# A change to a kernel

A Trainium2 kernel in raw Bass for eight cores. Each change is traced through the code before it is run; then its result is given, and at the end why.

## The reference

~~~python
import math
import jax, jax.numpy as jnp
from jax import lax
import numpy as np
D_MODEL = 1024
BATCH = 2
SEQ = 8192
DEPTH = 1
MIX_WIDTH = D_MODEL
HEAD_DIM = 64
ATTN_WIDTH = MIX_WIDTH // 2
CONV_DIM = MIX_WIDTH - ATTN_WIDTH
N_Q_HEADS = ATTN_WIDTH // HEAD_DIM
N_KV_HEADS = 2
GQA_GROUP = N_Q_HEADS // N_KV_HEADS
KV_WIDTH = N_KV_HEADS * HEAD_DIM
N_CONV_GROUPS = CONV_DIM // HEAD_DIM
WINDOW = 128
BLOCK = 128
CONV_WIDTH = 3
NUM_BUCKETS = 32
MAX_DISTANCE = 128
D_FF = 2816
EPS = 1e-6
IN_SPLITS = (ATTN_WIDTH, ATTN_WIDTH + KV_WIDTH, ATTN_WIDTH + 2 * KV_WIDTH,
             ATTN_WIDTH + 2 * KV_WIDTH + CONV_DIM,
             ATTN_WIDTH + 2 * KV_WIDTH + 2 * CONV_DIM)
IN_COLS = ATTN_WIDTH + 2 * KV_WIDTH + 3 * CONV_DIM
kernel_name = "hymba_swa_sink_shortconv_macaron_t5bias"
def rms_norm(x, g):
    x32 = x.astype(jnp.float32)
    inv = lax.rsqrt(jnp.mean(x32 * x32, axis=-1, keepdims=True) + EPS)
    return (x32 * inv * g.astype(jnp.float32)).astype(x.dtype)
def swiglu(h, w_gate, w_up, w_down):
    return (jax.nn.silu(h @ w_gate) * (h @ w_up)) @ w_down
def t5_causal_bucket(dist):
    n = jnp.maximum(dist, 0)
    max_exact = NUM_BUCKETS // 2
    large = max_exact + (jnp.log(jnp.maximum(n, 1).astype(jnp.float32) / max_exact)
                         / math.log(MAX_DISTANCE / max_exact)
                         * (NUM_BUCKETS - max_exact)).astype(jnp.int32)
    large = jnp.minimum(large, NUM_BUCKETS - 1)
    return jnp.where(n < max_exact, n, large)
def band(t):
    pad = [(0, 0)] * t.ndim
    pad[1] = (1, 0)
    prev = jnp.pad(t, pad)[:, :-1]
    return jnp.concatenate([prev, t], axis=2)
def sliding_window_sink_attention(q, k, v, sinks, rel_table):
    b, s, _ = q.shape
    nb = s // BLOCK
    qb = q.reshape(b, nb, BLOCK, N_KV_HEADS, GQA_GROUP, HEAD_DIM).astype(jnp.float32)
    kb = band(k.reshape(b, nb, BLOCK, N_KV_HEADS, HEAD_DIM)).astype(jnp.float32)
    vb = band(v.reshape(b, nb, BLOCK, N_KV_HEADS, HEAD_DIM)).astype(jnp.float32)
    scores = jnp.einsum('bnqhgd,bnjhd->bnhgqj', qb, kb) * (HEAD_DIM ** -0.5)
    qi = jnp.arange(BLOCK, dtype=jnp.int32)[:, None]
    kj = jnp.arange(2 * BLOCK, dtype=jnp.int32)[None, :]
    dist = qi + BLOCK - kj
    bias = rel_table.astype(jnp.float32)[t5_causal_bucket(dist)]
    bias = bias.transpose(2, 0, 1).reshape(N_KV_HEADS, GQA_GROUP, BLOCK, 2 * BLOCK)
    key_abs = (jnp.arange(nb, dtype=jnp.int32)[:, None] * BLOCK
               + jnp.arange(2 * BLOCK, dtype=jnp.int32)[None, :] - BLOCK)
    valid = ((dist >= 0) & (dist < WINDOW))[None, :, :] & (key_abs >= 0)[:, None, :]
    valid = valid[None, :, None, None, :, :]
    scores = jnp.where(valid, scores + bias, -jnp.inf)
    sink = sinks.astype(jnp.float32).reshape(N_KV_HEADS, GQA_GROUP)[:, :, None, None]
    m = jnp.maximum(jnp.max(scores, axis=-1, keepdims=True), sink)
    p = jnp.exp(scores - m)
    denom = jnp.sum(p, axis=-1, keepdims=True) + jnp.exp(sink - m)
    out = jnp.einsum('bnhgqj,bnjhd->bnqhgd', p / denom, vb)
    return out.reshape(b, s, ATTN_WIDTH).astype(q.dtype)
def causal_short_conv(u, w):
    return lax.conv_general_dilated(
        u, w[:, None, :].astype(u.dtype), window_strides=(1,),
        padding=[(CONV_WIDTH - 1, 0)], dimension_numbers=('NWC', 'WIO', 'NWC'),
        feature_group_count=u.shape[-1])
def setup_inputs(seed: int = 0) -> dict:
    key = jax.random.key(seed)
    ks = jax.random.split(key, 20)
    f32 = jnp.float32
    def nrm(k, shape, scale):
        return jax.random.normal(k, shape, f32) * scale
    def gain(k, shape):
        return 1.0 + 0.02 * jax.random.normal(k, shape, f32)
    L = DEPTH
    return {
        "x": nrm(ks[0], (BATCH, SEQ, D_MODEL), 1.0),
        "rel_bias_table": nrm(ks[1], (NUM_BUCKETS, N_Q_HEADS), 0.5),
        "ffn1_norm": gain(ks[2], (L, D_MODEL)),
        "ffn1_w_gate": nrm(ks[3], (L, D_MODEL, D_FF), D_MODEL ** -0.5),
        "ffn1_w_up": nrm(ks[4], (L, D_MODEL, D_FF), D_MODEL ** -0.5),
        "ffn1_w_down": nrm(ks[5], (L, D_FF, D_MODEL), D_FF ** -0.5),
        "mix_norm": gain(ks[6], (L, D_MODEL)),
        "w_in": nrm(ks[7], (L, D_MODEL, IN_COLS), D_MODEL ** -0.5),
        "conv_w": nrm(ks[8], (L, CONV_WIDTH, CONV_DIM), CONV_WIDTH ** -0.5),
        "attn_sinks": nrm(ks[9], (L, N_Q_HEADS), 0.5),
        "attn_out_norm": gain(ks[10], (L, ATTN_WIDTH)),
        "conv_out_norm": gain(ks[11], (L, CONV_DIM)),
        "w_out": nrm(ks[12], (L, MIX_WIDTH, D_MODEL), MIX_WIDTH ** -0.5),
        "ffn2_norm": gain(ks[13], (L, D_MODEL)),
        "ffn2_w_gate": nrm(ks[14], (L, D_MODEL, D_FF), D_MODEL ** -0.5),
        "ffn2_w_up": nrm(ks[15], (L, D_MODEL, D_FF), D_MODEL ** -0.5),
        "ffn2_w_down": nrm(ks[16], (L, D_FF, D_MODEL), D_FF ** -0.5),
        "final_norm": gain(ks[17], (D_MODEL,)),
    }
def reference(x, rel_bias_table, ffn1_norm, ffn1_w_gate, ffn1_w_up, ffn1_w_down,
              mix_norm, w_in, conv_w, attn_sinks, attn_out_norm, conv_out_norm,
              w_out, ffn2_norm, ffn2_w_gate, ffn2_w_up, ffn2_w_down, final_norm):
    for l in range(DEPTH):
        x = x + 0.5 * swiglu(rms_norm(x, ffn1_norm[l]), ffn1_w_gate[l], ffn1_w_up[l], ffn1_w_down[l])
        h = rms_norm(x, mix_norm[l])
        z = h @ w_in[l]
        q, k, v, u, gate_b, gate_c = jnp.split(z, IN_SPLITS, axis=-1)
        attn = sliding_window_sink_attention(q, k, v, attn_sinks[l], rel_bias_table)
        conv = gate_b * causal_short_conv(gate_c * u, conv_w[l])
        mixed = jnp.concatenate([rms_norm(attn, attn_out_norm[l]),
                                 rms_norm(conv, conv_out_norm[l])], axis=-1)
        x = x + mixed @ w_out[l]
        x = x + 0.5 * swiglu(rms_norm(x, ffn2_norm[l]), ffn2_w_gate[l], ffn2_w_up[l], ffn2_w_down[l])
    return rms_norm(x, final_norm)
~~~

## The kernel

This version passes the check below. Parts that the changes do not touch are left out, as marked.

~~~python
import math
import numpy as np
import concourse.bass as bass
import concourse.mybir as mybir
from concourse.bass_utils import run_bass_kernel_spmd
from contextlib import ExitStack
F32 = mybir.dt.float32
BF16 = mybir.dt.bfloat16
AF = mybir.ActivationFunctionType
ALU = mybir.AluOpType
D = 1024
DFF = 2816
# ... lines 13 to 27 left out
def ffn_entries(tag):
    out = []
    for p in range(NPAIR):
        out.append((tag + "g", p))
        out.append((tag + "u", p))
    for n in list(range(9, 12)) + list(range(12)):
        out.append((tag + "d", n))
# ... lines 35 to 42 left out
class Sched:
# ... lines 44 to 59 left out
    def op(self, eng, fn, reads=(), writes=(), dma=None, extra=()):
        E = self.engs[eng]
        rk, wk = set(), set()
        for v in reads:
            rk.update(v)
        for v in writes:
            wk.update(v)
        need = list(extra)
        for k in rk | wk:
            r = self.R(k)
            if r.w is not None:
                need.append(r.w)
        for k in wk:
            need.extend(self.R(k).r.values())
        if dma is not None:
            dma["count"] += 16
            tok = (dma["sem"], dma["count"], None)
        else:
            E["count"] += 1
            tok = (E["sem"], E["count"], eng)
        mx = {}
        for (sem, val, src) in need:
            if src == "pe" and eng == "pe" and dma is None:
                continue
            k = id(sem)
            if k not in mx or mx[k][1] < val:
                mx[k] = (sem, val)
        waits = []
        for k, (sem, val) in mx.items():
            if E["waited"].get(k, 0) >= val:
                continue
            E["waited"][k] = val
            waits.append((sem, val))
        E["ops"].append((waits, fn, tok))
        sid = id(tok[0])
        for k in rk:
            self.R(k).r[sid] = tok
        for k in wk:
            r = self.R(k)
            r.w = tok
            r.r = {}
        return tok
    def emit(self, block, final_waits=()):
        def runner(name):
            def body(e):
# ... lines 105 to 109 left out
                if name == "sp":
                    for (sem, val, _) in final_waits:
# ... lines 112 to 119 left out
class Ten:
# ... lines 121 to 123 left out
    def k(self, *idx):
        key = tuple((i.start, i.stop) if isinstance(i, slice) else i for i in idx)
        got = self.memo.get(key)
        if got is None:
            off = np.zeros((1,), np.int64)
            dims = list(self.shape[1:])
            full = list(idx) + [slice(None)] * (len(dims) - len(idx))
            for d, i in zip(dims, full):
                if isinstance(i, slice):
                    ar = np.arange(i.start or 0, d if i.stop is None else i.stop)
                else:
                    ar = np.array([i])
                off = (off[:, None] * d + ar[None, :]).reshape(-1)
            lo = self.addr + off * self.isz
            got = self.memo[key] = frozenset(np.unique(lo // BLK).tolist()) | frozenset(np.unique((lo + self.isz - 1) // BLK).tolist())
        return got
# ... lines 140 to 144 left out
        self.at = 16512
# ... lines 146 to 160 left out
def build_program():
# ... lines 162 to 177 left out
    with ExitStack() as es:
# ... lines 179 to 194 left out
        for i in range(2):
            rden.append(M.take(es, "rden%d_sb" % i, [128, 8, 1], F32))
# ... lines 197 to 199 left out
        def overlay(*makers):
# ... lines 201 to 208 left out
            es.enter_context(nc.sbuf_tensor("ov%d" % at0, [128, size // 4], F32))
# ... lines 210 to 232 left out
        def mk_a_mix(e):
# ... lines 234 to 238 left out
            ns["pT"] = M.take(e, "pT_sb", [128, 2, 4, 512], BF16)
# ... lines 240 to 269 left out
        cuT, vaug, uS, bS, pT = ns["cuT"], ns["vaug"], ns["uS"], ns["bS"], ns["pT"]
        B, atmp, anf, anb = ns["B"], ns["atmp"], ns["anf"], ns["anb"]
        xh, identf, hsl = ns["xh"], ns["identf"], ns["hsl"]
        psall = es.enter_context(nc.psum_tensor("psall", [128, 8, 512], F32))
        ps = [psall[:, i, :] for i in range(8)]
        def PB(*b):
            return frozenset(("ps", i) for i in b)
        S = Sched(nc, es)
# ... lines 278 to 290 left out
        def w_issue():
            while st_["issued"] < NE and st_["issued"] < st_["released"] + NSLOT:
# ... lines 293 to 295 left out
                if kind == "m":
# ... lines 297 to 299 left out
                    kk = w.k(slice(0, 2 * nch))
                else:
# ... lines 302 to 304 left out
                    kk = w.k(slice(0, 4), slice(0, c))
# ... lines 306 to 311 left out
        def release(k):
            for _ in range(k):
# ... lines 314 to 320 left out
        def w_add(n, o, i0, i1, op):
            w, c = W[n % NSLOT], w_cols(n)
            S.op("dve", lambda e: e.tensor_tensor(out=w[:, o, 0:c], in0=w[:, i0, 0:c], in1=w[:, i1, 0:c], op=op),
                 reads=[w.k(i0, slice(0, c)), w.k(i1, slice(0, c))], writes=[w.k(o, slice(0, c))])
# ... lines 325 to 334 left out
        def later(tag, fn):
            bg.append((tag, fn))
        def drain(k=1):
            for _ in range(k):
                if bg:
                    bg.pop(0)[1]()
        def flush():
            while bg:
                bg.pop(0)[1]()
        low = []
        def drain_low(k):
            for _ in range(k):
                if low:
                    low.pop(0)()
        def need(tag):
            while any(t == tag for t, _ in bg):
                bg.pop(0)[1]()
# ... lines 352 to 374 left out
        def rstd_of(b, n, scale, r):
            S.op("act", lambda e: e.activation(out=ps[b][:, 0:n], in_=ps[b][:, 0:n], func=AF.Ln, scale=scale, bias=epst[:, 0:1]),
                 reads=[PB(b), epst.k()], writes=[PB(b)])
            S.op("act", lambda e: e.activation(out=r[:, 0:n], in_=ps[b][:, 0:n], func=AF.Exp, scale=-0.5),
# ... lines 379 to 417 left out
        def put(o, ok, src, sk, scale=1.0):
            S.op("act", lambda e: e.activation(out=o, in_=src, func=AF.Copy, scale=scale), reads=[sk], writes=[ok])
# ... lines 420 to 430 left out
        jobs, pend = [], []
# ... lines 432 to 434 left out
        def sq_step(n):
            for _ in range(n):
                if jobs and len(pend) < NSQ:
                    job = jobs.pop(0)
# ... lines 439 to 442 left out
                    pend.append((job, q, now[0]))
        def flush_pend(age=0):
            while pend and now[0] - pend[0][2] >= min(age, pend[0][0][7]):
                (x, kc, t, b, start, stop, done, _), q, _ = pend.pop(0)
# ... lines 447 to 450 left out
        def all_jobs():
            while jobs or pend:
# ... lines 453 to 461 left out
        def ffn(st, tag, x, lead, lead_mid, between, has_halo, pre_jobs, after_mm, done0, done1, low_hook):
# ... lines 463 to 579 left out
            def halo_gu(j, ng, nu):
# ... lines 581 to 592 left out
                S.op("pe", mm, reads=[wg.k(slice(0, 4)), wu.k(slice(0, 4)), hh.k()], writes=[PB(b)])
                S.op("act", lambda e: e.activation(out=hsl[:], in_=ps[b][:, 0:256], func=AF.Silu), reads=[PB(b)], writes=[hsl.k()])
                S.op("dve", lambda e: e.tensor_tensor(out=ah[:, 2 * j:2 * j + 2, :].rearrange("p a b -> p (a b)"), in0=ps[b][:, 256:512],
                                                      in1=hsl[:], op=ALU.mult),
                     reads=[PB(b), hsl.k()], writes=[ah.k(slice(2 * j, 2 * j + 2))])
# ... lines 598 to 602 left out
            def row(o, t, now_=True):
                c = rcount[t]
                rcount[t] += 1
                jobs.append((x, o, t, 6 + t, c == 0, c == 7, (done0, done1)[t] if c == 7 else None, 2))
# ... lines 607 to 647 left out
            def dget(k):
                while len(dn) < 3 * k + 3:
                    dn.append(consume((tag + "d", ([9, 10, 11] + list(range(12)))[len(dn)])))
# ... lines 651 to 655 left out
            def t_sum(o, a_, b_, lo, hi):
                def ap(v):
                    return T[:, TI[v[1]], lo:hi, :] if v[0] == "t" else A[:, lo:hi, BQ[v[1]], :]
                def ke(v):
                    return T.k(TI[v[1]], slice(lo, hi)) if v[0] == "t" else A.k(slice(lo, hi), BQ[v[1]])
# ... lines 661 to 667 left out
            def plain_jg(k, t, jg, mid=None):
                n = dget(k)[jg]
                w = W[n % NSLOT]
                for o in (3, 7):
# ... lines 672 to 678 left out
                    S.op("pe", mm, reads=[w.k(2 * (o // 4) + fh, slice(0, NJ[jg] * 128)) for fh in range(2)]
# ... lines 680 to 687 left out
            def dprod(dp, P, start, then=None):
# ... lines 689 to 693 left out
                for jg in range(3):
# ... lines 695 to 711 left out
                    S.op("pe", mm, reads=[w.k(wi, slice(0, NJ[jg] * 128))] + [rk(j) for j in js(jg)], writes=[PB(b)])
# ... lines 713 to 719 left out
            def down_halo(k, dp, b):
# ... lines 721 to 730 left out
                S.op("pe", mm, reads=[W[n % NSLOT].k(slice(0, 4), slice(0, NJ[jg] * 128)) for jg, n in enumerate(ns_)] + [ah.k()], writes=[PB(b)])
# ... lines 732 to 738 left out
            jobs.extend(pre_jobs)
# ... lines 740 to 797 left out
        def mixer(st, x, norm_t1, done0, done1):
# ... lines 799 to 817 left out
            def wchunk(n, c):
                w = W[n % NSLOT]
                flat = w[:].rearrange("p a b -> p (a b)")
                return (lambda kc: flat[:, c * 1024 + kc * 128:c * 1024 + (kc + 1) * 128]), w.k(slice(2 * c, 2 * c + 2))
            def proj(wc, t, bank, c0=0, n=None, rows=None):
                n = width(t) if n is None else n
                need(("h", t))
                wf, wk = wc
                for kcs in ((0, 1, 2, 3), (4, 5, 6, 7)):
                    def mm(e, kcs=kcs):
                        for kc in kcs:
                            inst = e.matmul(ps[bank][:, 0:n], lhsT=wf(kc), rhs=h_ap(kc, t, c0, c0 + n), start=(kc == 0), stop=(kc == 7))
                        return inst
                    S.op("pe", mm, reads=[h_k(kc, t) for kc in kcs] + [wk], writes=[PB(bank)])
            def cp(eng, o, ok, i, ik):
                if eng == "act":
                    S.op("act", lambda e: e.activation(out=o, in_=i, func=AF.Copy), reads=[ik], writes=[ok])
                else:
                    S.op(eng, lambda e: e.tensor_copy(out=o, in_=i), reads=[ik], writes=[ok])
            S.op("pool", lambda e: e.memset(vaug[:], 1.0), writes=[vaug.k()])
            if st == 0:
                def halo_cols(e):
                    e.tensor_copy(out=vaug[:, 0, 0, 64:65], in_=halo[:, 0:1])
                    return e.tensor_copy(out=vaug[:, 0, 1, 64:65], in_=halo[:, 0:1])
                S.op("pool", halo_cols, reads=[halo.k()], writes=[vaug.k(0)])
            else:
                cp("pool", kT[:, 0:128], kT.k(slice(0, 128)), kprev[:], kprev.k())
                cp("pool", vaug[:, 0], vaug.k(0), vprev[:], vprev.k())
                cp("pool", cuT[:, :, 0:2], cuT.k(slice(None), slice(0, 2)), cuprev[:, :, 0:2], cuprev.k())
            n0 = consume(("m", 0))
            n1 = consume(("m", 1))
            c_k, c_v = wchunk(n0, 0), wchunk(n0, 1)
            c_q = [wchunk(n0, 2), wchunk(n1, 0), wchunk(n1, 1), wchunk(n1, 2)]
            def kv(t):
                n = width(t)
                lb0 = 0 if t == "h" else 1 + 4 * t
                nb = n // 128
                b = bankS()
                proj(c_k, t, b)
                cp("act", kT[:, lb0 * 128:lb0 * 128 + n], kT.k(slice(lb0 * 128, lb0 * 128 + n)), ps[b][:, 0:n], PB(b))
                b2 = bankS()
                def mmv(e):
                    for j in range(nb):
                        for kc in range(8):
                            inst = e.matmul(ps[b2][:, j * 128:(j + 1) * 128], lhsT=h_ap(kc, t, j * 128, (j + 1) * 128),
                                            rhs=c_v[0](kc), start=(kc == 0), stop=(kc == 7))
                    return inst
                S.op("pe", mmv, reads=hall(t) + [c_v[1]], writes=[PB(b2)])
                S.op("dve", lambda e: e.tensor_copy(out=vaug[:, lb0:lb0 + nb, :, 0:64],
                                                    in_=ps[b2][:, 0:nb * 128].rearrange("p (b k d) -> p b k d", b=nb, k=2, d=64)),
                     reads=[PB(b2), vaug.k(slice(lb0, lb0 + nb))], writes=[vaug.k(slice(lb0, lb0 + nb))])
            def qs(t):
                for c in range(4):
                    b = bankS()
                    proj(c_q[c], t, b)
                    cp("act", qT[:, c, t * 512:(t + 1) * 512], qT.k(c, slice(t * 512, (t + 1) * 512)), ps[b], PB(b))
                    drain(2)
            kv(0)
            norm_t1()
            qs(0)
            for jc in range(2):
                S.op("dve", lambda e, jc=jc: e.scalar_tensor_tensor(out=B[:, jc, :], in0=eb[:, jc, :], scalar=8.0, in1=mk[:, jc, :],
                                                                    op0=ALU.mult, op1=ALU.add),
                     reads=[eb.k(jc), mk.k(jc)], writes=[B.k(jc)])
            if st == 0:
                kv("h")
            kv(1)
            qs(1)
            release(2)
            cwide = [False]
            def cbank(pool):
                if cwide[0]:
                    return bank6()
                return bankM()
            ub_ = [0, 0]
            def conv_uc(i, t, cs):
                ub = ub_[0]
                ub_[0] ^= 1
                b1 = cbank("M")
                c0, n = (126, 2) if t == "h" else (0, 512)
# ... lines 898 to 903 stand in the diff
                S.op("dve", lambda e: e.tensor_tensor(out=cuT[:, i, d0:d0 + n], in0=ps[b2][:, 0:n], in1=uS[:, ub, 0:n], op=ALU.mult),
                     reads=[PB(b2), uS.k(ub)], writes=[cuT.k(i, slice(d0, d0 + n))])
            def conv_by(i, t, cs):
                bb = ub_[1]
                ub_[1] ^= 1
# ... lines 909 to 914 stand in the diff
                        c0 = t * 512 + r
                        inst = e.matmul(ps[by], lhsT=diag[:, i * 3 + r, :], rhs=cuT[:, i, c0:c0 + 512], start=(r == 0), stop=(r == 2))
                    return inst
                S.op("pe", mmy, reads=[diag.k(slice(3 * i, 3 * i + 3)), cuT.k(i, slice(t * 512, t * 512 + 514))], writes=[PB(by)])
                S.op("dve", lambda e: e.tensor_tensor(out=conv[:, i, t * 512:(t + 1) * 512], in0=ps[by], in1=bS[:, bb, :], op=ALU.mult),
                     reads=[PB(by), bS.k(bb)], writes=[conv.k(i, slice(t * 512, (t + 1) * 512))])
            def tsl(t):
                return slice(t * 512, (t + 1) * 512)
            def conv_norm_A(t):
                S.op("act", lambda e: e.activation(out=hq[:, t], in_=conv[:, :, tsl(t)], func=AF.Square),
                     reads=[conv.k(slice(None), tsl(t))], writes=[hq.k(t)])
            def conv_norm_B(t):
                b = bankN()
                def mmn(e):
                    for i in range(4):
                        inst = e.matmul(ps[b], lhsT=ones[:], rhs=hq[:, t, i, :], start=(i == 0), stop=(i == 3))
                    return inst
                S.op("pe", mmn, reads=[hq.k(t), ones.k()], writes=[PB(b)])
                r = next_rs()
                rstd_of(b, 512, 1.0 / 512, r)
                for i in range(4):
                    S.op("dve", lambda e, i=i: e.scalar_tensor_tensor(
                        out=mix[:, 4 + i, tsl(t)], in0=conv[:, i, tsl(t)], scalar=gains[:, G_CONVN + i:G_CONVN + i + 1], in1=r[:],
                        op0=ALU.mult, op1=ALU.mult),
                        reads=[conv.k(i, tsl(t)), r.k(), gains.k()], writes=[mix.k(4 + i, tsl(t))])
            if st == 0:
# ... lines 941 to 946 stand in the diff
                    att_n[0] += 1
                pb = pbs[lb]
                q0 = lb * 128
                ba = 2 * jc
                kcol = (lb + jc) * 128
                def mms(e):
                    for kv_ in range(2):
                        inst = e.matmul(ps[ba + kv_].rearrange("p (c q) -> p c q", c=4), lhsT=kT[kv_ * 64:(kv_ + 1) * 64, kcol:kcol + 128],
                                        rhs=qT[kv_ * 64:(kv_ + 1) * 64, 0:4, q0:q0 + 128], start=True, stop=True)
                    return inst
                S.op("pe", mms, reads=[kT.k(slice(kcol, kcol + 128)), qT.k(slice(None), slice(q0, q0 + 128))], writes=[PB(ba, ba + 1)])
# ... lines 958 to 966 stand in the diff
                    def mmpv(e, kv_=kv_):
                        for c in range(4):
                            for jc in range(2):
                                inst = e.matmul(ps[6 + kv_][:, c * 65:(c + 1) * 65],
                                                lhsT=pT[:, pb, jc * 2 + kv_, c * 128:(c + 1) * 128],
                                                rhs=vaug[:, lb + jc, kv_, 0:65], start=(jc == 0), stop=(jc == 1))
                        return inst
                    S.op("pe", mmpv, reads=[pT.k(pb), vaug.k(slice(lb, lb + 2))], writes=[PB(6 + kv_)])
                rd = rden[pb]
                def dens(e):
                    for kv_ in range(2):
                        den = ps[6 + kv_][:, 0:260].rearrange("p (c e) -> p c e", e=65)[:, :, 64:65]
                        inst = e.tensor_tensor(out=rd[:, kv_ * 4:(kv_ + 1) * 4, 0:1], in0=den, in1=esink[:, kv_ * 4:(kv_ + 1) * 4, 0:1], op=ALU.add)
                    return inst
                S.op("dve", dens, reads=[PB(6, 7), esink.k()], writes=[rd.k()])
                S.op("dve", lambda e: e.reciprocal(out=rd[:, :, 0:1], in_=rd[:, :, 0:1]), reads=[rd.k()], writes=[rd.k()])
                def normz(e):
                    for kv_ in range(2):
                        pvv = ps[6 + kv_][:, 0:260].rearrange("p (c e) -> p c e", e=65)[:, :, 0:64]
                        inst = e.tensor_tensor(
                            out=atmp[:, pb, kv_ * 256:(kv_ + 1) * 256].rearrange("p (c d) -> p c d", d=64),
                            in0=pvv, in1=rd[:, kv_ * 4:(kv_ + 1) * 4, 0:1].broadcast_to([128, 4, 64]), op=ALU.mult)
                    return inst
                S.op("dve", normz, reads=[PB(6, 7), rd.k()], writes=[atmp.k(pb)])
                s_ = sm[pb]
                S.op("act", lambda e: e.activation(out=anf[:, pb, :], in_=atmp[:, pb, :], func=AF.Square, accum_out=s_[:, 0:1]),
                     reads=[atmp.k(pb)], writes=[anf.k(pb), s_.k()])
                S.op("act", lambda e: e.activation(out=s_[:, 1:2], in_=s_[:, 0:1], func=AF.Ln, scale=1.0 / 512, bias=epst[:, 0:1]),
                     reads=[s_.k(), epst.k()], writes=[s_.k()])
                S.op("act", lambda e: e.activation(out=s_[:, 2:3], in_=s_[:, 1:2], func=AF.Exp, scale=-0.5), reads=[s_.k()], writes=[s_.k()])
            def att_N(lb):
                pb = pbs[lb]
                s_ = sm[pb]
                S.op("dve", lambda e: e.scalar_tensor_tensor(
                    out=anb[:, pb, :], in0=atmp[:, pb, :], scalar=s_[:, 2:3], in1=gattn[:], op0=ALU.mult, op1=ALU.mult),
                    reads=[atmp.k(pb), s_.k(), gattn.k()], writes=[anb.k(pb)])
            def att_C(lb):
                pb = pbs[lb]
                q0 = lb * 128
                b = bankM()
                def mmt(e):
                    for c in range(4):
                        inst = e.matmul(ps[b][:, c * 128:(c + 1) * 128], lhsT=anb[:, pb, c * 128:(c + 1) * 128], rhs=identb[:],
                                        start=True, stop=True)
                    return inst
                S.op("pe", mmt, reads=[anb.k(pb), identb.k()], writes=[PB(b)])
                S.op("dve", lambda e: e.tensor_copy(out=mix[:, 0:4, q0:q0 + 128], in_=ps[b].rearrange("p (c q) -> p c q", c=4)),
                     reads=[PB(b)], writes=[mix.k(slice(0, 4), slice(q0, q0 + 128))])
            units = []
            cs_ = {}
            def u_uc(i, t, first):
                if first:
                    n = consume(("m", 2 + i))
                    cs_[i] = [wchunk(n, c) for c in range(3)]
                    if st == 0:
                        conv_uc(i, "h", cs_[i])
                conv_uc(i, t, cs_[i])
            def u_by(i, t, last):
                conv_by(i, t, cs_[i])
                if i == 3:
                    conv_norm_A(t)
                if last:
                    release(1)
            for i in range(4):
                for t in range(2):
                    units.append(lambda i=i, t=t: u_uc(i, t, t == 0))
                for t in range(2):
                    units.append(lambda i=i, t=t: u_by(i, t, t == 1))
            nb_ = 8
            nsteps = nb_ + 2
            ncu = len(units)
            for step in range(nsteps):
                todo = ((step + 1) * ncu) // nsteps - (step * ncu) // nsteps
                if step < nb_:
# ... lines 1041 to 1061 stand in the diff
            oc = [wchunk(on[o // 3], o % 3) for o in range(8)]
            wb = [0]
            wst = {}
            def wout_half(t, o, half):
                if half == 0:
                    wst[(t, o)] = wb[0]
                    wb[0] = (wb[0] + 1) % 6
                b = wst[(t, o)]
                for kcs in ((range(4),) if half == 0 else (range(4, 6), range(6, 8))):
                    def mmo(e, kcs=kcs):
                        for kc in kcs:
                            inst = e.matmul(ps[b], lhsT=oc[o][0](kc), rhs=mix[:, kc, tsl(t)], start=(kc == 0), stop=(kc == 7))
                        return inst
                    S.op("pe", mmo, reads=[mix.k(kc, tsl(t)) for kc in kcs] + [oc[o][1]], writes=[PB(b)])
# ... lines 1076 to 1082 stand in the diff
                tick()
            def wout(t, o):
                wout_half(t, o, 0)
                wout_half(t, o, 1)
            for o in range(0, 3):
                wout_half(0, o, 0)
            conv_norm_B(0)
            for o in range(3, 6):
                wout_half(0, o, 0)
            conv_norm_B(1)
            if st == 0:
                cp("pool", kprev[:], kprev.k(), kT[:, 1024:1152], kT.k(slice(1024, 1152)))
                cp("pool", vprev[:], vprev.k(), vaug[:, 8], vaug.k(8))
                cp("pool", cuprev[:, :, 0:2], cuprev.k(), cuT[:, :, 1024:1026], cuT.k(slice(None), slice(1024, 1026)))
            for o in range(0, 6):
                wout_half(0, o, 1)
                row_flush()
            for o in range(6, 8):
                wout(0, o)
                row_flush()
            for o in range(8):
                wout(1, o)
                row_flush()
                if o >= 1:
                    drain(2)
                if o in (2, 5, 7):
                    release(1)
                if o == 2:
                    n = st_["consumed"]
                    w_sums(n)
                    w_sums(n + 1)
        def load(dst, src, sem, wk, eng="sp", extra=()):
            return S.op(eng, lambda e: e.dma_start(out=dst, in_=src), writes=[wk], dma=sem, extra=extra)
        x0, x1 = X
        toks = []
        load(gains[:, 0:NGCOL], gains_d, su["gains"], gains.k(), "act")
        for t in range(2):
            for i in range(4):
                toks.append(load(x0[:, t, 2 * i:2 * i + 2, :].rearrange("p a b -> p (a b)"), x_d[0, t][:, i * 1024:(i + 1) * 1024],
                                 xsem[4 * t + i], x0.k(t, slice(2 * i, 2 * i + 2)), "act" if t == 0 and i % 2 == 1 else "sp"))
        S.op("pool", lambda e: e.memset(ones[:], 1.0), writes=[ones.k()])
        S.op("pool", lambda e: e.memset(epst[:], EPS), writes=[epst.k()])
        S.op("act", lambda e: e.activation(out=sm[0][:, 8:9], in_=epst[:, 0:1], func=AF.Ln), reads=[epst.k()], writes=[sm[0].k()])
        gates[0] = [toks[5]]
        w_issue()
        load(xh[:].rearrange("p a b -> p (a b)"), xh_d, su["xh"], xh.k(), "sp", [(wsem[1]["sem"], 16, None)])
        load(identf[:], ident_d, su["ident"], identf.k(), "sp")
        load(gattn[:], gattn_d, su["gattn"], gattn.k(), "sp")
        load(esink[:, :, 0], sinks_d, su["sinks"], esink.k(), "sp")
        load(halo[:, 0:1], halo_d, su["halo"], halo.k(), "sp")
        def load_bias(st):
            eb, mk = MX[st]["eb"], MX[st]["mk"]
            at = [(S.engs["pe"]["sem"], S.engs["pe"]["count"], "pe")]
            load(eb[:].rearrange("p a b -> p (a b)"), bias_d, bsem[0], eb.k(), "sp", at)
            load(mk[:].rearrange("p a b -> p (a b)"), mask_d, bsem[1], mk.k(), "sp", at)
        def setup2():
            later("setup", lambda: S.op("dve", lambda e: e.tensor_copy(out=identb[:], in_=identf[:]), reads=[identf.k()], writes=[identb.k()]))
            def mkdiag(i):
                def f(e):
                    for r in range(3):
                        col = G_CONVW + r * 4 + i
                        inst = e.tensor_scalar(out=diag[:, i * 3 + r, :], in0=identf[:], scalar1=gains[:, col:col + 1],
                                               scalar2=None, op0=ALU.mult)
                    return inst
                S.op("dve", f, reads=[identf.k(), gains.k()], writes=[diag.k(slice(3 * i, 3 * i + 3))])
            for i in range(4):
                later("setup", lambda i=i: mkdiag(i))
        def norm_full(x, t, b, step=8):
            for k0 in range(0, 8, step):
                for kc in range(k0, k0 + step):
                    sq_row(x, kc, t)
                norm_mm(t, b, range(k0, k0 + step))
            r = next_rs()
            rstd_of(b, width(t), 1.0 / D, r)
            return r
        for t in range(2):
            r = norm_full(x0, t, 6 + t, 2)
            for kc in range(8):
                h_mul(x0, kc, t, G_FFN1, r)
        bg.extend(h_sums()[:3])
# ... lines 1163 to 1167 left out
        def fin_mul(st, x, kc, t, r):
# ... lines 1169 to 1172 left out
            if kc % 2 == 1:
                n = t * 4 + kc // 2
                last_out[n] = S.op("sp", lambda e: e.dma_start(out=out_d[st, t][:, (kc - 1) * 512:(kc + 1) * 512],
                                                               in_=x[:, t, kc - 1:kc + 1, :].rearrange("p a b -> p (a b)")),
                                   reads=[x.k(t, slice(kc - 1, kc + 1))], dma=osem[n])
# ... lines 1178 to 1186 left out
        for st in range(2):
# ... lines 1188 to 1209 left out
            def norm_t1(x=x):
                sq_step(3)
                flush_pend()
                assert not jobs
                drain(8)
            def ffn2_h(t, x=x):
                def f(r):
                    for kc in range(8):
                        later(("h", t), lambda kc=kc: h_mul(x, kc, t, G_FFN2, r))
                        if t == 1 and kc == 3:
                            bg.append(h_sums()[0])
# ... lines 1221 to 1223 left out
            def lead_mid2(x=x):
                sq_step(NSQ)
                flush_pend()
                assert not jobs
                bg.extend(h_sums()[1:4])
            if first:
# ... lines 1230 to 1240 left out
                def after_mm2():
                    for t in range(2):
                        for kc in range(8):
                            later(("h", t), lambda kc=kc, t=t: h_mul(x1, kc, t, G_FFN1, pre[t]))
                            if t == 1 and kc == 3:
                                bg.append(h_sums()[0])
                    bg.extend(h_sums()[1:4])
                    n = st_["consumed"] + 3
                    later_sums.append(n)
                later_sums = []
                fin_bg = []
                def fin_later(t, x=x):
                    def f(r):
                        for kc in range(8):
                            fin_bg.append(lambda kc=kc, r=r: fin_mul(0, x, kc, t, r))
# ... lines 1256 to 1283 left out
def kernel(x, rel_bias_table, ffn1_norm, ffn1_w_gate, ffn1_w_up, ffn1_w_down, mix_norm, w_in, conv_w, attn_sinks,
# ... lines 1285 to 1294 left out
    for n, (kind, p) in enumerate(fe):
# ... lines 1296 to 1299 left out
        else:
# ... lines 1301 to 1303 left out
            for q in range(4):
                for j in range(4 * jg, 4 * jg + nj):
                    f, o = 2 * j + q % 2, dp + 4 * (q // 2)
                    blk.append(Wt[kind][f * 128:(f + 1) * 128, o * 128:(o + 1) * 128])
# ... lines 1308 to 1345 left out
    for jc in range(2):
        dist = q + 128 - (jc * 128 + j)
        valid = (dist >= 0) & (dist < 128)
        biasT[:, jc] = tbl[_t5_bucket(dist)].transpose(0, 2, 1)
        maskT[:, jc] = np.where(valid[:, None, :], f32(0.0), f32(-240000.0))
# ... lines 1351 to 1356 left out
    for c in range(NCORE):
# ... lines 1358 to 1361 left out
        in_maps.append({
# ... lines 1363 to 1375 left out
~~~

## The check

Each version is built for the chip and then run in the instruction-level simulator with its race detector on. The run must end, and the outputs must be finite and agree with the reference within bounds. A version can fail by a data race, a semaphore race, a deadlock, NaN or inf, wrong values, a read of memory that it has not written, or a refusal by the build. The simulator fills memory that was never written with NaN and refuses most reads of bytes that still belong to an earlier tile.

## Change 1, to the kernel above

~~~diff
--- before.py
+++ after.py
@@ -898,6 +898,8 @@
                 proj(cs[0], t, b1, c0, n)
                 S.op("act", lambda e: e.activation(out=uS[:, ub, 0:n], in_=ps[b1][:, 0:n], func=AF.Copy),
                      reads=[PB(b1)], writes=[uS.k(ub)])
+                if t != "h":
+                    exp_now()
                 b2 = cbank("S")
                 proj(cs[1], t, b2, c0, n)
                 d0 = 0 if t == "h" else 2 + t * 512
@@ -909,6 +911,7 @@
                 b1 = cbank("M")
                 proj(cs[2], t, b1)
                 S.op("act", lambda e: e.activation(out=bS[:, bb, :], in_=ps[b1], func=AF.Copy), reads=[PB(b1)], writes=[bS.k(bb)])
+                exp_now()
                 by = cbank("S")
                 def mmy(e):
                     for r in range(3):
@@ -941,6 +944,7 @@
                 S.op("act", lambda e: e.activation(out=esink[:, :, 0:1], in_=esink[:, :, 0:1], func=AF.Exp), reads=[esink.k()], writes=[esink.k()])
             att_n = [0]
             pbs = {}
+            exps = []
             def att_A(lb, jc):
                 if jc == 0:
                     pbs[lb] = att_n[0] % 2
@@ -958,9 +962,12 @@
                 S.op("dve", lambda e: e.tensor_tensor(out=psall[:, ba:ba + 2, :], in0=psall[:, ba:ba + 2, :],
                                                       in1=B[:, jc, :].rearrange("p (a b) -> p a b", a=2), op=ALU.add),
                      reads=[PB(ba, ba + 1), B.k(jc)], writes=[PB(ba, ba + 1)])
-                S.op("act", lambda e: e.activation(out=pT[:, pb, 2 * jc:2 * jc + 2, :], in_=psall[:, ba:ba + 2, :],
-                                                   func=AF.Exp, scale=0.125),
-                     reads=[PB(ba, ba + 1)], writes=[pT.k(pb, slice(2 * jc, 2 * jc + 2))])
+                exps.append(lambda: S.op("act", lambda e: e.activation(out=pT[:, pb, 2 * jc:2 * jc + 2, :], in_=psall[:, ba:ba + 2, :],
+                                                                       func=AF.Exp, scale=0.125),
+                                         reads=[PB(ba, ba + 1)], writes=[pT.k(pb, slice(2 * jc, 2 * jc + 2))]))
+            def exp_now():
+                if exps:
+                    exps.pop(0)()
             def att_B(lb):
                 pb = pbs[lb]
                 for kv_ in range(2):
@@ -1041,21 +1048,25 @@
                     att_A(step, 0)
                 else:
                     cwide[0] = True
-                for _ in range(todo - todo // 2):
+                    while exps:
+                        exp_now()
+                if 3 <= step:
+                    att_C(step - 3)
+                if 2 <= step:
+                    att_N(step - 2)
+                if units:
+                    units.pop(0)()
+                if step < nb_:
+                    att_A(step, 1)
+                for _ in range(todo - 1):
                     if units:
                         units.pop(0)()
-                if step < nb_:
-                    att_A(step, 1)
-                if 2 <= step:
-                    att_N(step - 2)
-                for _ in range(todo // 2):
-                    if units:
-                        units.pop(0)()
-                if 2 <= step:
-                    att_C(step - 2)
                 if 1 <= step < nb_ + 1:
+                    while len(exps) > 2:
+                        exp_now()
                     att_B(step - 1)
                 drain(1)
+            att_C(nb_ - 1)
             while units:
                 units.pop(0)()
             on = [consume(("m", 6)), consume(("m", 7)), consume(("m", 8))]
@@ -1076,7 +1087,7 @@
                 if half == 1:
                     S.op("dve", lambda e: e.tensor_tensor(out=x[:, t, o, :], in0=ps[b], in1=x[:, t, o, :], op=ALU.add),
                          reads=[PB(b), x.k(t, o)], writes=[x.k(t, o)])
-                    jobs.append((x, o, t, 6 + t, o == 0, o == 7, (done0, done1)[t] if o == 7 else None, 4 - 2 * t))
+                    jobs.append((x, o, t, 6 + t, o == 0, o == 7, (done0, done1)[t] if o == 7 else None, 4 if t == 0 and o < 6 else 2))
             def row_flush():
                 sq_step(2)
                 flush_pend(4)
~~~

### Trace

1. Hunks in order.
 - 898: `conv_uc` calls `exp_now()` after the uS copy, unless `t` is "h".
 - 909: `conv_by` calls `exp_now()` after the bS copy.
 - 941: a Python list `exps` is created.
 - 958: the Exp from banks `ba, ba+1` into `pT[:, pb, 2*jc:2*jc+2]` becomes a lambda appended to `exps`; `exp_now` pops one.
 - 1041: the step loop is reordered. `att_C` runs three steps behind instead of two, one unit stands between `att_A(step, 0)` and `att_A(step, 1)`, a `while len(exps) > 2` stands before `att_B`, and `att_C(nb_ - 1)` follows the loop.
 - 1076: the last job field changes for t = 0, o = 6, 7 from 4 to 2.

2. How dependencies are formed. `S.op` computes waits from the last writer and readers recorded at the moment of the Python call: `r = self.R(k)`, `need.append(r.w)`. An op held back in a lambda is therefore ordered after every conflicting op called before it. Do the closures hold the right values? `pb`, `ba` and `jc` are locals or arguments of one `att_A` call, so each lambda keeps its own. `exp_now` is defined before any unit runs; `kv` and `qs` do not call it. Names close.

3. Trip counts. `nsteps` = 10 and `ncu` = 4 × (2 + 2) = 16. `todo` for steps 0 to 9 is 1, 2, 1, 2, 2, 1, 2, 1, 2, 2. Each unit makes exactly one `exp_now` call; the halo call makes none because of `if t != "h"`. Each step below 8 appends two exps. Write (b,jc) for an exp.

4. Can the queue hold an exp whose banks are about to be rewritten? `ba = 2 * jc`, so every jc = 0 call uses banks 0, 1 and every jc = 1 call uses banks 2, 3.
 - Step 0: append (0,0); the unit pops it; append (0,1). Left: (0,1).
 - Step 1: `att_A(1,0)` rewrites banks 0, 1 after (0,0) was issued, which is fine. The unit pops (0,1). `att_A(1,1)` rewrites banks 2, 3, fine. The second unit pops (1,0). Left: (1,1). `att_B(0)` has both halves.
 - Step 2: `att_A(2,0)` is fine since (1,0) was issued. The unit pops (1,1). `att_A(2,1)` is fine. `todo - 1` is 0, so no more units. Left: (2,0), (2,1). `while len(exps) > 2` does not fire. `att_B(1)` has both halves.

5. Step 3, the next trip. Its first action is `att_A(3, 0)`. Is (2,0) issued before it? Between the end of step 2 and this call stands only `drain(1)`, which pops `bg`, not `exps`. The body of `att_A` has no `exp_now`. So the matmuls `ps[ba + kv_]` with `start=True` write block 3's scores into banks 0, 1, and the bias add is called on them, while (2,0) is still a lambda.
 The unit then pops (2,0). Its `S.op` reads PB(0, 1), whose last writer is now block 3's add. The ScalarE waits for that add and writes exp of block 3's scores into `pT[:, 0, 0:2]`, block 2's slot.
 `att_A(3,1)` next overwrites banks 2, 3 with (2,1) still pending; the second unit pops (2,1), which reads block 3's current-block scores. `att_B(2)` then multiplies these weights with `vaug[:, 2:4]`.

6. Does the `while` before `att_B` rescue it? At step 3 it sees (3,0), (3,1), length 2, and does nothing. It guarantees that the previous block's exps exist before `att_B`, but not that they were issued before the banks were rewritten.

7. Middle and later trips. Step 5 starts with (4,0), (4,1). `att_A(5,0)` rewrites banks 0, 1; the unit pops (4,0), late. `att_A(5,1)` rewrites banks 2, 3; the length is 3, so the `while` pops (4,1), late. Left: (5,0), (5,1). Steps 4, 6 and 7 begin with two pending in the same way. At step 8 the `else` branch flushes (7,0), (7,1) before any wide bank is used, so block 7 is right. Blocks 2 to 6 take the weights of blocks 3 to 7, in both values of `st`.

8. Is this a race rather than wrong values? Each late exp is a tracked reader after the new add, and the new matmul waited for the old add as last writer. The next `att_A` on those banks waits for the late exp. All accesses are ordered, only to the wrong contents. The add runs on the Vector engine and the exp on ScalarE, with a semaphore wait between them. No bank collision follows here.

9. Could the result be NaN or unwritten memory? Banks 0 to 3 hold finite written scores; masked entries carry -240000, which exp at scale 0.125 takes to zero. Each query still has valid entries and the sink in its denominator. Both halves come from the same wrong block, so the output is a smooth, finite average with wrong weights. Queries and keys of block b+1 are unrelated to those of block b, so the softmax weights differ at full size, and the attention RMS norm keeps their contribution at ordinary size in `mixed`.

10. The reordering of C and N. `att_C(step - 3)` reads `anb` at the other parity from the one `att_N(step - 2)` writes. `att_C` reaches blocks 0 to 6 at steps 3 to 9, and `att_C(7)` follows the loop after `att_N(7)` at step 9. `att_N(step - 2)` precedes `att_B(step - 1)`, and `atmp` and `sm` differ in parity there. The exps of block 2 reuse `pT` slot 0 after `att_B(0)` was called. These orders hold.

11. The job age. `min(age, pend[0][0][7])` with 2 instead of 4 lets the last two t = 0 squares be summed sooner; `pend` is popped only from its front, so the start and stop order stays. The code of `sq_step` that fills the squares is partly left out, but its write is issued before the job enters `pend` by the printed order. No fault shows.

12. Deadlock: every wait refers to a token of an op already called, so no cycle arises. No new memory is taken, and the operands of the Exp are unchanged.

13. Weighing: the one fault found is certain and independent of schedule. From step 3 on, the score banks are overwritten before the deferred Exp is recorded, so five of eight blocks per half get another block's attention weights. The forecast is an orderly run with finite outputs that differ from the reference beyond the bounds.

Verdict before the run: it gives wrong values (chance of passing: 3 in 100).

### Result

The version gave wrong values.

~~~text
output 0 (2, 8192, 1024): relative error 4.336e-01 (under 2e-2 is asked for); farthest at (1, 7727, 672): -0.9381170272827148 for 2.1259355545043945
~~~

## Trying a fix

Trace step 5 found it: relative error 4.336e-01 at output 0, farthest at (1, 7727, 672), fits `att_A` recording new scores before the deferred Exp. The repair must issue the same-bank Exp first; the head of `att_A` covers both bank pairs and every step.

~~~diff
--- before.py
+++ after.py
@@ -947,4 +947,6 @@
             exps = []
             def att_A(lb, jc):
+                while len(exps) > 1:
+                    exp_now()
                 if jc == 0:
                     pbs[lb] = att_n[0] % 2
~~~

Appends alternate between banks 0, 1 and banks 2, 3, so one entry left at the head of `att_A` always belongs to the other pair. After both calls of a step at most that step's own two exps remain, so `att_B(step - 1)` has its weights. The guard fires at steps 3 and 6; step 8 still flushes. It takes no memory and adds no wait on a later op. The left-out job code is a small remaining risk. Chance of passing: 93 in 100.

The patched version passed the check.

The run confirms that the guard at the head of `att_A` cures the fault in the simulator; the patched version was not run on a chip. It issues (2,0) at step 3 and (5,0) at step 6 ahead of the new scores, and with these two out of the queue every Exp of blocks 2 to 6 is called earlier than in the failing version. `while len(exps) > 2` no longer fires; lowering that bound to 1 was another place. The C and N order and the job age passed with the rest, neither tested alone.

## Why change 1 failed

`S.op` records dependencies at call time, so an op kept in a lambda protects its source from nothing called earlier. Since `ba = 2 * jc`, each call of `att_A` reuses the banks of the previous block's call with the same `jc`, and the Exp that reads them has to be issued first. Before the change the Exp was called inside `att_A`, right after the add. The recorded program itself computes the wrong thing, so a chip would be harmed too (not run).

The trace in hindsight. Step 5 decided it: between the end of step 2 and `att_A(3, 0)` nothing calls `exp_now`. The recount agrees: in the failing version two Exps are pending at the start of steps 3 to 8, of which step 8 flushes its pair in time.

Step 11 rested partly on the left-out body of `sq_step`. The result shows wrong values and no reported race, as step 8 held. The patched version keeps the C and N order and the job age, which closes steps 10 and 11 for the simulator.

To carry over. When an op is deferred in a queue and the tracker records dependencies at call time, count the queue at each call that rewrites the op's source, carrying the count from trip to trip, since a trip with few pops leaves its surplus to the next; a bound placed before the consumer does not by itself keep the source from being overwritten.
